# A change to a kernel

A Trainium2 kernel in Tile. Each change is traced through the code before it is run; then its result is given, and at the end why.

## The inputs

From the reference program:

~~~python
D_MODEL = 1024
BATCH = 1
SEQ = 256
DEPTH = 1
HEAD_DIM = 64
N_HEADS_A = 8
N_KV_A = 2
GQA_GROUP = N_HEADS_A // N_KV_A
N_HEADS_B = 8
WIDTH_A = N_HEADS_A * HEAD_DIM
WIDTH_B = N_HEADS_B * HEAD_DIM
KV_WIDTH_A = N_KV_A * HEAD_DIM
IN_WIDTH = WIDTH_A + 2 * KV_WIDTH_A + 3 * WIDTH_B
D_FF = 2816
CONV_WIDTH = 3
GRID_W = 64
ROPE_THETA = 10000.0
ROPE_AXIS_DIM = HEAD_DIM // 2
Q_BLOCK = 128
DIL_BLOCK = 64
DILATED_PATTERNS = ((128, 1), (512, 4), (2048, 16))
NORM_EPS = 1e-6
NEG_INF = -1e30
DEPTH_2 = 2
CTX_LEN = 256
ATT_HEADS = 8
ATT_HEAD_DIM = 64
ATT_QK_DIM = ATT_HEADS * 2 * ATT_HEAD_DIM
ATT_V_DIM = ATT_HEADS * 2 * ATT_HEAD_DIM
ROPE_BASE = 10000.0
ROPE_PAIRS = ATT_HEAD_DIM // 4
SSD_D_INNER = 2 * D_MODEL
SSD_HEAD_DIM = 64
SSD_HEADS = SSD_D_INNER // SSD_HEAD_DIM
SSD_GROUPS = 8
SSD_STATE = 128
SSD_CONV = 5
SSD_CHUNK = 128
SSD_CONV_DIM = SSD_D_INNER + 2 * SSD_GROUPS * SSD_STATE
D_FF_2 = 4 * D_MODEL
N_BRANCH = 2
N_MOD = 6
_drawn_inputs = setup_inputs
def setup_inputs(seed=0):
    out = dict(first_inputs(seed))
    for name, value in second_inputs(seed + 1).items():
        if name != "x":
            out[name + "_2"] = value
    return out
def setup_inputs(seed=0):
    import zlib
    import numpy as np
    out = dict(_drawn_inputs(seed))
    spreads = {}
    factors = {'conv_b': 4.52,
     'norm_mix_g_2': 4.553,
     'conv_b_2': 8.0,
     'ssd_d_2': 8.0,
     'ssd_norm_g_2': 7.683,
     'lambda_q1_2': 4.79,
     'lambda_k1_2': 8.0,
     'lambda_q2_2': 8.0,
     'lambda_k2_2': 8.0,
     'attn_subln_g_2': 8.0}
    for name, (base, spread) in spreads.items():
        noise = np.random.default_rng([zlib.crc32(name.encode()), seed]).standard_normal(out[name].shape)
        drawn = base * np.exp(spread * noise) if base else spread * noise
        out[name] = __import__('jax').numpy.asarray(drawn.astype(out[name].dtype))
    for name, factor in factors.items():
        out[name] = (out[name] * factor).astype(out[name].dtype)
    return out
~~~

## The kernel

This version passes the check below. Parts that the changes do not touch are left out, as marked.

~~~python
# ... lines 1 to 5 stand in the diff
import concourse.tile as tile
from concourse import mybir
from concourse.bass_utils import run_bass_kernel_spmd
F32 = mybir.dt.float32
F32R = mybir.dt.float32r
I32 = mybir.dt.int32
# ... lines 12 to 17 stand in the diff
SEGS = (slice(256, 512), slice(0, 256))
EPS = 1e-6
ADD, SUB, MUL, MIN, MAX = ALU.add, ALU.subtract, ALU.mult, ALU.min, ALU.max
B1_W = {"n1": 8, "n2": 8, "cb": 44, "cw": 132, "qag": 64, "kag": 64, "qbc": 1, "kbc": 1}
B1_O, _o = {}, 0
# ... lines 23 to 36 left out
VEC_N = _o
# ... lines 38 to 43 left out
def bmid(ap, n):
    p, w = ap.shape
    return ap.rearrange("p (o w) -> p o w", o=1).broadcast_to([p, n, w])
def blast(ap, n):
# ... lines 48 to 54 stand in the diff
     [[("ao", 0)], [("ao", 1)], [("o", 2)], [("o", 3)], [], [], [], []]),
)
class Stream:
    def __init__(self, gen):
# ... lines 59 to 64 left out
class Build:
    def __init__(self, tc, aps, es, stop=None):
        self.tc, self.nc, self.a, self.es, self.stop = tc, tc.nc, aps, es, stop
        self.pin = False
    def pool(self, name, bufs=1, space=None, reuse=None, side=None):
        kw = {} if side is None else {"side": side}
        if space is not None:
            kw["space"] = space
        if reuse:
            kw["reuse_waits"] = reuse
        return self.tc.tile_pool(name=name, bufs=bufs, **kw)
    def wload(self, src, nk=8, cols=256):
        nc = self.nc
        raw = self.wraw.tile([P, 8, 256], F32, tag="raw", name="raw")
        nc.sync.dma_start(raw[:, :nk, :cols], src)
        w = []
        for c in range(0, cols, 128):
            hi = self.whl.tile([P, 8, 128], F32R, tag="whi", name="whi")
            lo = self.whl.tile([P, 8, 128], F32R, tag="wlo", name="wlo")
            r = raw[:, :nk, c:c + 128]
            h = hi[:, :nk, :]
            nc.scalar.copy(h, r)
            nc.vector.tensor_tensor(out=lo[:, :nk, :], in0=r, in1=h.bitcast(F32), op=SUB)
            w.append((hi, lo))
        return w
    def wloadB(self, src, pool, bufs):
        nc = self.nc
        raw = self.wraw.tile([P, 8, 256], F32, tag="raw", name="raw")
        nc.sync.dma_start(raw, src)
        hi = pool.tile([P, 8, 256], F32R, tag="whB", name="whB", bufs=bufs)
        lo = pool.tile([P, 8, 256], F32R, tag="wlB", name="wlB", bufs=bufs)
        for c in range(0, 256, 128):
            r, h = raw[:, :, c:c + 128], hi[:, :, c:c + 128]
            nc.scalar.copy(h, r)
            nc.vector.tensor_tensor(out=lo[:, :, c:c + 128], in0=r, in1=h.bitcast(F32), op=SUB)
        return hi, lo
    def mmA_g(self, out, w, m, x, tok, nk=8, k0=0, start=True, stop=True):
        whi, wlo = w[m]
        xhi, xlo = x
        for k in range(nk):
            a, b = whi[:, k, :], wlo[:, k, :]
            xh, xl = xhi(k0 + k, tok), xlo(k0 + k, tok)
# ... lines 107 to 110 left out
    def mmA(self, *args, **kw):
        for _ in self.mmA_g(*args, **kw):
            pass
# ... lines 114 to 117 left out
        for _ in self.mmH_g(*args, **kw):
            pass
    def mmB_g(self, out, w, x, tok, ks=range(8), start=True):
        whi, wlo = w
        xhi, xlo = x
        kw = dict(skip_group_check=len(ks) < 8)
        for k in ks:
            xh, xl = xhi(k, tok), xlo(k, tok)
            self.mmul(out, xh, whi[:, k, :], start=start and k == 0, stop=False, **kw)
            self.mmul(out, xh, wlo[:, k, :], start=False, stop=False, **kw)
            self.mmul(out, xl, whi[:, k, :], start=False, stop=k == 7, **kw)
            yield 3 * 256
    def mmB(self, *args, **kw):
        for _ in self.mmB_g(*args, **kw):
            pass
    def split(self, hi, lo, src):
        nc = self.nc
        nc.scalar.copy(hi, src)
        nc.vector.tensor_tensor(out=lo, in0=src, in1=hi.bitcast(F32), op=SUB)
    def rsqrt(self, v, pool, n, tag="nw"):
        nc = self.nc
        p = v.shape[0]
        ti = pool.tile([p, n], F32, tag=tag + "t", name="nwt")
        y = pool.tile([p, n], F32, tag=tag + "y", name="nwy")
        nc.vector.tensor_scalar(out=ti.bitcast(I32), in0=v.bitcast(I32), scalar1=1, scalar2=None,
                                op0=ALU.arith_shift_right)
        nc.vector.tensor_scalar(out=y.bitcast(I32), in0=ti.bitcast(I32), scalar1=-1.0,
                                scalar2=float(0x5F3759DF), op0=MUL, op1=ADD)
        for _ in range(3):
            nc.vector.tensor_tensor(out=ti, in0=y, in1=y, op=MUL)
            nc.vector.scalar_tensor_tensor(out=ti, in0=ti, scalar=-0.5, in1=v, op0=MUL, op1=MUL)
            nc.vector.scalar_tensor_tensor(out=y, in0=ti, scalar=1.5, in1=y, op0=ADD, op1=MUL)
        return y
    def fnorm(self, src, kts, n, dim, pool):
        nc = self.nc
        pool = self.cp
        acc = pool.tile([P, n], F32, tag="sqa", name="sqa")
        for i, k in enumerate(kts):
            if i == 0:
                nc.scalar.activation(out=acc, in_=src(k), func=AF.Square)
            else:
# ... lines 159 to 172 stand in the diff
        y = pool.tile([P, nt], F32, tag=f"nty{nt}", name="nty")
        nc.vector.tensor_scalar(out=ti.bitcast(I32), in0=v.bitcast(I32), scalar1=1, scalar2=None,
                                op0=ALU.arith_shift_right)
        nc.vector.tensor_scalar(out=y.bitcast(I32), in0=ti.bitcast(I32), scalar1=-1.0,
                                scalar2=float(0x5F3759DF), op0=MUL, op1=ADD)
        for c in (-3.0, -12.0, -768.0):
            for t in range(nt):
                o = slice(t, t + 1)
                nc.vector.tensor_scalar(out=ti[:, o], in0=y[:, o], scalar1=y[:, o], scalar2=v[:, o], op0=MUL, op1=MUL)
            for t in range(nt):
                o = slice(t, t + 1)
                nc.vector.scalar_tensor_tensor(out=y[:, o], in0=ti[:, o], scalar=c, in1=y[:, o], op0=ADD, op1=MUL)
        dg = pool.tile([P, n], F32, tag=f"ndg{nt}", name="ndg")
        pr = self.psC.tile([P, 512], F32, tag="C", name="psr")
        for t in range(nt):
            o = slice(t * P, (t + 1) * P)
            nc.vector.tensor_scalar(out=dg[:, o], in0=self.con("ident"), scalar1=y[:, t:t + 1], scalar2=-1.0 / 8192,
                                    op0=MUL, op1=MUL)
            self.mmul(pr[:, o], self.one1, dg[:, o], start=True, stop=True)
        return pr[:, :n]
# ... lines 193 to 195 left out
    def v1(self, k, i=0, n=None):
        o = B1_O[k] + i
        return self.vb1[:, o:o + (B1_W[k] if n is None else n)]
# ... lines 199 to 201 left out
    def setup(self):
        nc, a, es = self.nc, self.a, self.es
        cp = self.cp = es.enter_context(self.pool("const"))
        self.wraw = es.enter_context(self.pool("wraw", 3))
        self.hp = es.enter_context(self.pool("hp"))
        self.dr = es.enter_context(self.pool("dr", space=DRAM))
        self.mm = es.enter_context(self.pool("mm", 3, space=PSUM))
        self.psA = es.enter_context(self.pool("psA", 2, space=PSUM))
        self.psB = es.enter_context(self.pool("psB", 1, space=PSUM))
        self.psC = es.enter_context(self.pool("psC", 1, space=PSUM))
        self.psD = es.enter_context(self.pool("psD", 1, space=PSUM))
        self.cons = cp.tile([P, CON_N], F32, name="cons")
        self.vecs = cp.tile([P, VEC_N], F32, name="vecs")
        self.one1 = cp.tile([P, P], F32, name="one1")
        nc.vector.memset(self.one1, 1.0)
    def hview(self, hi, lo):
        return (lambda k, t: hi[:, k, t], lambda k, t: lo[:, k, t])
    def transpose(self, out, in_):
        n = in_.shape[0]
        i = self.nc.tensor.transpose(out, in_, self.con("ident")[:n, :n])
        if self.pin:
            self.tc.keep_in_program_order(i)
    def mmul(self, *args, **kw):
        i = self.nc.tensor.matmul(*args, **kw)
        if self.pin:
            self.tc.keep_in_program_order(i)
# ... lines 228 to 234 stand in the diff
        nc.scalar.activation(out=th, in_=cT, func=AF.Tanh, scale=0.5)
        ch = wk.tile([P, 16], F32, name="chalf")
        nc.vector.tensor_scalar(out=ch, in0=cT, scalar1=0.5, scalar2=None, op0=MUL)
        nc.vector.scalar_tensor_tensor(
            out=cs[:, :, 0:2], in0=th.rearrange("p (k r) -> p k r", r=2), scalar=1.0,
            in1=ch.rearrange("p (k r) -> p k r", r=2), op0=ADD, op1=MUL)
        self.mod = [cp.tile([P, 48, 2], F32, name=f"mod{l}") for l in range(2)]
    def ada(self, l, j, pool):
        for _ in self.ada_g(l, j, pool, (self.psD, "D")):
            pass
    def ada_g(self, l, j, pool, psum, pend=None):
        nc = self.nc
        ps = psum[0].tile([P, 512], F32, tag=psum[1], name="psada")
        for i in range(2):
            raw = pool.tile([P, 8, 256], F32, tag="araw", name="araw", bufs=2)
            nc.sync.dma_start(raw, self.a["ada"][l, 2 * j + i])
            for kk in range(2):
                for q in range(4):
                    self.mmul(ps[32 * q:32 * q + 32, i * 256:(i + 1) * 256], self.cs[:, 2 * q + kk, :],
                                     raw[:, 2 * q + kk, :], start=kk == 0, stop=kk == 1,
                                     skip_group_check=True)
                yield 1024
        sb = pool.tile([P, 512], F32, tag="adasb", name="adasb")
        nc.scalar.copy(sb, ps)
        def later():
            pt = psum[0].tile([P, 512], F32, tag=psum[1], name="psadat")
            for i in range(4):
                self.transpose(pt[:, i * 128:(i + 1) * 128], sb[:, i * 128:(i + 1) * 128])
            m = self.mod[l][:, 4 * j:4 * j + 4, :]
            nc.vector.tensor_reduce(
                out=m, in_=pt.rearrange("p (t q r) -> p t r q", t=4, q=4)[:, :, 0:2, :], axis=AX.X, op=ADD)
            nc.vector.tensor_tensor(out=m, in0=m, in1=blast(self.vec(f"adab{l}", 4 * j, 4), 2), op=ADD)
        if pend is None:
            later()
        else:
            pend.append(later)
    def modcoef(self, l, which, g, col):
        nc = self.nc
        t = self.cp.tile([P, 8], F32, tag=f"A{which}{col}", name="Acoef")
        nc.vector.scalar_tensor_tensor(out=t, in0=self.mod[l][:, which * 8:which * 8 + 8, col], scalar=1.0,
                                       in1=g, op0=ADD, op1=MUL)
        return t
    def block1(self, xl, xc):
        nc, a = self.nc, self.a
        S = 256
# ... lines 280 to 287 stand in the diff
            raw = self.wraw.tile([P, 8, 256], F32, tag="raw", name="raw")
            wkv = [wf.tile([P, 8, 256], F32R, tag=n, name=n, bufs=2) for n in ("whB", "wlB")]
            for q in range(2):
                ks = slice(4 * q, 4 * q + 4)
# ... lines 292 to 334 stand in the diff
                for x in range(2):
                    nc.vector.tensor_tensor(out=gs[:, :, 32 * x:32 * x + 32],
# ... lines 337 to 346 stand in the diff
                    pend.pop(0)()
            def b4(ap, n):
                return ap.rearrange("p t (o d) -> p t o d", o=1).broadcast_to([P, 2, n, ap.shape[2]])
            def h64(ap):
# ... lines 351 to 374 stand in the diff
                        if t == 1 and i == 4:
                            flush()
                        yield n
                return ps
            def turn4(y, dst, scale=None):
                pt = self.mm.tile([P, 512], F32, tag="mm", name="ptq")
                for i in range(2):
                    for t in range(2):
                        self.transpose(pt[:, i * 256 + t * 128:i * 256 + t * 128 + 128], y[:, t, i * 128:(i + 1) * 128])
                p3 = pt.rearrange("p (i t) -> p i t", i=2)
                if scale is None:
                    nc.scalar.copy(dst, p3)
                else:
                    nc.scalar.activation(out=dst, in_=p3, func=AF.Identity, scale=scale)
            ready = set()
            def qk_g(ci, nm, q):
                ps = yield from products(ci)
                ps = ps.rearrange("p (t h d) -> p t h d", t=2, h=4)
                rs = hstat(ps, 4)
                if nm == "qa":
                    y = rope(ps, 4, tabs["q"])
                    nc.vector.tensor_scalar(out=sq8[:, :, 4 * q:4 * q + 4], in0=rs, scalar1=0.125, scalar2=None, op0=MUL)
# ... lines 397 to 403 stand in the diff
                          None if nm == "qa" else self.v1(nm + "c"))
                    ready.add((nm, q))
                pend.append(later)
            def v_g(ci, q):
                ps = yield from products(ci)
                for t in range(2):
                    nc.scalar.activation(out=vB[:, t, q * 256:(q + 1) * 256], in_=ps[:, t * 256:(t + 1) * 256], func=AF.Identity,
                                         scale=rt[:, t:t + 1])
                ready.add(("vb", q))
            def kv():
                p3 = pskv.rearrange("p (t c) -> p t c", t=2)
                for t in range(2):
                    nc.scalar.activation(out=vA[:, t, :], in_=p3[:, t, 128:], func=AF.Identity, scale=rt[:, t:t + 1])
# ... lines 417 to 423 stand in the diff
            mix = {"a": [wk.tile([P, 4, S], F32R, name="m" + n) for n in ("hi", "lo")]}
            sm, o, ss = {}, {}, {}
            for grp in "ab":
                sm[grp] = wk.tile([P, 2, 8], F32, name="sm" + grp)
                o[grp] = wk.tile([P, 2, 8, 64], F32, tag="o", name="o" + grp, bufs=2)
                ss[grp] = wk.tile([P, 2, 2], F32, name="ss" + grp)
            po = {}
            def scores(grp, h):
                j, rows = h // 2, slice(64 * (h % 2), 64 * (h % 2) + 64)
                q_, k_ = (qT["qa"][rows, j, :], qT["ka"][rows, h // 4, :]) if grp == "a" else (qT["qb"][rows, j, :], qT["kb"][rows, j, :])
                ps = self.psA.tile([P, 512], F32, tag="A", name="pss")
# ... lines 435 to 448 stand in the diff
                    src, sc = pr, [1.0, 1.0]
                for t in range(2):
                    nc.scalar.activation(out=pr[:, t, :], in_=src[:, t, :], func=AF.Exp, scale=sc[t],
                                         bias=mx[:, t:t + 1], accum_out=sm[grp][:, t, h:h + 1])
                return pr
            def turn(pr):
                pt = self.psB.tile([P, 512], F32, tag="B", name="ptp")
# ... lines 456 to 462 stand in the diff
                q, hh = h // 4, h % 4
                if hh == 0:
                    po[grp, q] = (self.psC if q == 0 else self.psD).tile([P, 512], F32, tag="CD"[q], name="po")
                ps = po[grp, q]
                for t in range(2):
                    for kt in range(2):
                        v = vA[:, kt, q * 64:(q + 1) * 64] if grp == "a" else vB[:, kt, h * 64:(h + 1) * 64]
                        self.mmul(ps[:, t * 256 + hh * 64:t * 256 + hh * 64 + 64], pT[:, kt, t * 128:(t + 1) * 128], v,
                                  start=kt == 0, stop=kt == 1, skip_group_check=True)
                if hh == 3:
                    hs = slice(4 * q, 4 * q + 4)
                    s = sm[grp][:, :, hs]
# ... lines 475 to 481 stand in the diff
                    v = wk.tile([P, 2], F32, name="mv" + grp)
                    nc.vector.tensor_tensor(out=v, in0=ss[grp][:, :, 0], in1=ss[grp][:, :, 1], op=ADD)
                    nc.vector.tensor_scalar(out=v, in0=v, scalar1=1.0 / 512, scalar2=EPS, op0=MUL, op1=ADD)
                    r = self.rsqrt(v, wk, 2, tag="mr" + grp)
                    og = wk.tile([P, 512], F32, tag="og", name="og")
                    nc.sync.dma_start(og, a["oab"]["ab".index(grp)])
                    for t in range(2):
                        v = o[grp][:, t].rearrange("p h d -> p (h d)")
                        nc.vector.scalar_tensor_tensor(out=v, in0=v, scalar=r[:, t:t + 1], in1=og, op0=MUL, op1=MUL)
            def mixed(grp):
                if grp == "b":
# ... lines 493 to 499 stand in the diff
                                           o[grp][:, t].rearrange("p h d -> p (h d)")[:, (2 * i + m) * 128:(2 * i + m + 1) * 128])
                    self.split(mhi[:, 2 * i:2 * i + 2], mlo[:, 2 * i:2 * i + 2], pt.rearrange("p (m t) -> p m t", m=2))
            wo, pso = {}, {}
            def wout_g(c, half):
                if half == 0:
                    w = self.wloadB(a["w_out"][c], wf, 2)
                    wo[c] = [[v[:, :, m * 128:(m + 1) * 128] for v in w] for m in range(2)]
                    pso[c] = self.mm.tile([P, 512], F32, tag="mm", name="psx")
                for m in range(2):
                    for k in range(4 * half, 4 * half + 4):
                        whi, wlo = wo[c][m]
                        out = pso[c][:, m * 256:(m + 1) * 256]
                        xh, xl_ = [v[:, k - 4 * half, :S] for v in mix["ab"[half]]]
                        self.mmul(out, whi[:, k, :], xh, start=k == 0 and m == 0, stop=False, skip_group_check=True)
# ... lines 514 to 540 stand in the diff
            n, prs, pts = len(units), {}, {}
            steps = B1_STEP
            for i in range(n + 2):
                step = steps[i] * 256
# ... lines 545 to 549 left out
                if i > 1:
                    grp, h = units[i - 2]
                    while grp == "b" and ("vb", h // 4) not in ready:
                        bg.run(1)
                    weigh(grp, h, pts.pop(i - 2))
                bg.run(step)
                if 0 < i <= n:
                    pts[i - 1] = turn(prs.pop(i - 1))
# ... lines 558 to 592 stand in the diff
                for i in range(2):
                    self.mmA(us[i], w, i, hx, tk)
                for i, u in enumerate(us):
                    ci = 2 * m + i
                    y = wk.tile([P, S], F32, tag=f"cy{i}", name="cy", bufs=4)
                    nc.scalar.activation(out=y, in_=u, func=AF.Identity, scale=self.v1("cw", 44 + ci, 1),
                                         bias=self.v1("cb", ci, 1))
                    nc.vector.scalar_tensor_tensor(out=y[:, 1:], in0=u[:, :S - 1], scalar=self.v1("cw", ci, 1),
                                                   in1=y[:, 1:], op0=MUL, op1=ADD)
                    nc.vector.scalar_tensor_tensor(out=y[:, :S - 1], in0=u[:, 1:], scalar=self.v1("cw", 88 + ci, 1),
                                                   in1=y[:, :S - 1], op0=MUL, op1=ADD)
                    ys.append(y)
                nc.scalar.activation(out=ys[0], in_=ys[0], func=AF.Gelu_apprx_tanh)
                nc.vector.tensor_tensor(out=ys[0], in0=ys[0], in1=ys[1], op=MUL)
                self.split(ghi[:, m, :], glo[:, m, :], ys[0])
            gx = self.hview(ghi, glo)
            h0 = self.new_h()
            self.mix_h(0, xc, 1, wk, h0)
            for c in range(4):
                ps = [self.mm.tile([P, 512], F32, tag="mm", name=f"psd{m}") for m in range(2)]
# ... lines 613 to 631 left out
    def mix_h(self, l, x, col, wk, h):
        A = self.modcoef(l, 1, self.vec(f"nmix{l}"), col)
        self.modulated(wk, x, 256 * col, A, lambda k: self.mod[l][:, k, col:col + 1], *h)
    def new_h(self):
        return (self.hp.tile([P, 8, 512], F32R, tag="hhi", name="hhi"), self.hp.tile([P, 8, 512], F32R, tag="hlo", name="hlo"))
    def dt_part(self, l, hx):
        nc, a = self.nc, self.a
        with ExitStack() as es:
            wk = es.enter_context(self.pool("dtw", reuse="tile"))
            w = self.wload(a["w_dt"][l], cols=128)
            ps = self.mm.tile([P, 512], F32, tag="mm", name="psdt")
            self.mmH(ps, w, 0, hx, SEGS)
            T = lambda n: wk.tile([64, 512], F32, name=n)
            v, e, w1, q, dtT = T("dv"), T("de"), T("dw"), T("dq"), T("dtT")
# ... lines 646 to 663 left out
            cp = self.cp
# ... lines 665 to 667 left out
            pt = self.psB.tile([P, 512], F32, tag="B", name="ptdt")
# ... lines 669 to 683 left out
            pt = self.psB.tile([P, 512], F32, tag="B", name="ptcs")
# ... lines 685 to 694 left out
    def attention(self, l, hx, NQ):
# ... lines 696 to 699 left out
        with ExitStack() as es:
# ... lines 701 to 719 left out
                t1 = wk.tile([P, 256], F32, tag="rt", name="rt", bufs=2)
# ... lines 721 to 725 left out
            half = lambda c: slice(64 * c, 64 * c + 64)
            lat, ctx = slice(0, 256), slice(256, 512)
            def v_g(p, t2s):
                if p not in Vs:
                    Vs[p] = (wk.tile([P, 4, 256], F32, tag="V", name="V", bufs=2), self.wloadB(a["w_v"][l, p], wk, 1))
                V, w = Vs[p]
                for t2 in t2s:
                    ps = self.mm.tile([P, 512], F32, tag="mm", name="psv2")
                    for t in range(2):
                        tt = 2 * t2 + t
                        yield from self.mmB_g(ps[:, t * 256:(t + 1) * 256], w, hx, slice(tt * 128, (tt + 1) * 128))
                    nc.scalar.copy(V[:, 2 * t2:2 * t2 + 2, :], ps.rearrange("p (a b) -> p a b", a=2))
            def qk_g(h):
# ... lines 739 to 752 left out
                ps = self.mm.tile([P, 512], F32, tag="mm", name="psk2")
# ... lines 754 to 757 left out
                ps = self.mm.tile([P, 512], F32, tag="mm", name="psq2")
# ... lines 759 to 774 left out
            def scores(h, us):
# ... lines 776 to 782 left out
                pr = []
                for c in range(2):
                    ps = self.psA.tile([P, 512], F32, tag="A", name="pss2")
                    pt_ = wk.tile([P, 512], F32, tag=f"pr{c}", name="pr2", bufs=2)
                    mx = wk.tile([P, 2], F32, tag=f"mx{c}", name="mx2", bufs=2)
# ... lines 788 to 810 left out
                pT = wk.tile([P, 4, 128], F32, tag="pT", name="pT2", bufs=2)
# ... lines 812 to 825 left out
                junk = wk.tile([P, 128], F32, tag="junk", name="junk")
# ... lines 827 to 884 left out
        tq = slice(0, NQ)
# ... lines 886 to 895 left out
            ps = self.mm.tile([P, 512], F32, tag="mm", name="psao")
# ... lines 897 to 902 left out
        tq = slice(0, NQ)
        w = self.wload(self.a["w_" + g][l, c])
        for m in range(2):
            ps = self.mm.tile([P, 512], F32, tag="mm", name="ps" + g)
# ... lines 907 to 912 left out
    def fill_g(self, l, jobs, hx, att, NQ, wk, tags=("th", "th")):
        for job, c in jobs:
# ... lines 915 to 918 left out
    def ssd(self, l, hx, NQ, att):
        nc, a = self.nc, self.a
        lat_only = NQ == 256
        tq = slice(0, NQ)
        self.yd = None if lat_only else self.dr.tile([8, P, 512], F32, tag="yd", name="yd")
        ys = []
        SQ = self.ssq = self.cp.tile([P, 512], F32, tag="ssq", name="ssq")
        with ExitStack() as es:
# ... lines 927 to 948 left out
                ps = self.mm.tile([P, 512], F32, tag="mm", name="psB")
                yield from self.mmA_g(ps, w, 0, hx, slice(0, 512))
                conv(ps, 512, 16 + g, BT)
                ps = self.mm.tile([P, 512], F32, tag="mm", name="psC")
# ... lines 953 to 958 left out
                    ps = self.mm.tile([P, 512], F32, tag="mm", name="psxs")
# ... lines 960 to 966 left out
                    ps = self.mm.tile([P, 512], F32, tag="mm", name="psz")
# ... lines 968 to 1064 left out
                    py = self.psA.tile([P, 512], F32, tag="A", name="psy")
# ... lines 1066 to 1129 left out
            self.pin = False
        return ys
    def ysplit(self, l, kt, hi, lo, y):
        nc = self.nc
        gv = self.vec(f"ssdg{l}", kt, 1)
        nc.scalar.activation(out=hi, in_=y, func=AF.Identity, scale=gv)
        nc.vector.scalar_tensor_tensor(out=lo, in0=y, scalar=gv, in1=hi.bitcast(F32), op0=MUL, op1=SUB)
    def merge_mlp(self, l, hx, ys, NQ, xsrc, es_x, es_op):
        nc, a = self.nc, self.a
        last = l == 1
        tq = slice(0, NQ)
        cols = range(NQ // 256)
        segs = (tq,) if last else SEGS
        xp = es_x.enter_context(self.pool(f"x{l + 1}", reuse="tile", side="right"))
        xs = []
        for col in cols:
            t = xp.tile([P, 8, 256], F32, name=f"x{l}{col}")
            nc.sync.dma_start(t, xsrc[col])
            xs.append(t)
        with ExitStack() as es:
            wk = es.enter_context(self.pool("mg", reuse="tile"))
# ... lines 1151 to 1157 stand in the diff
                for kt in range(8):
                    t = wk.tile([P, 512], F32, tag="yr", name="yr", bufs=3)
                    nc.sync.dma_start(t, self.yd[kt])
                    self.ysplit(l, kt, yh[:, kt, :], yl[:, kt, :], t)
                    ys[kt] = (yh[:, kt, :], yl[:, kt, :])
            yx = (lambda k, t: ys[k][0][:, t], lambda k, t: ys[k][1][:, t])
            for c in range(4):
                ps = [self.mm.tile([P, 512], F32, tag="mm", name="psso") for _ in range(2)]
                for i, kh in enumerate((1, 0)):
                    w = self.wload(a["w_so"][l, c, kh])
                    for m in range(2):
                        self.mmA(ps[m][:, tq], w, m, yx, tq, k0=8 * kh, start=i == 0, stop=i == 1)
                    if l == 0:
                        self.ada(0, 4 + 2 * c + i, wk)
# ... lines 1172 to 1179 left out
            ms = []
# ... lines 1181 to 1185 left out
            mx = (lambda k, t: ms[k][0][:, t], lambda k, t: ms[k][1][:, t])
# ... lines 1187 to 1193 left out
                        ps = self.mm.tile([P, 512], F32, tag="mm", name="pso")
# ... lines 1195 to 1199 left out
        with ExitStack() as es:
            wk = es.enter_context(self.pool("mlp", reuse="tile"))
            h = self.new_h()
            for t in segs:
                col = t.start // 256
                A = self.modcoef(l, 4, self.vec(f"nmlp{l}"), col)
                self.modulated(wk, xs[col], 256 * col, A, lambda k, col=col: self.mod[l][:, 24 + k, col:col + 1], *h)
            hx = self.hview(*h)
# ... lines 1208 to 1212 left out
                        ps = self.mm.tile([P, 512], F32, tag="mm", name="psm1")
# ... lines 1214 to 1229 left out
                        ps = self.mm.tile([P, 512], F32, tag="mm", name="psm2")
# ... lines 1231 to 1249 left out
    def layer(self, l, xs, h, es_x, es_new):
        nc = self.nc
        NQ = 512 if l == 0 else 256
        with ExitStack() as es:
            self.mix_h(l, xs[0], 0, es.enter_context(self.pool("ph", reuse="tile")), h)
        hx = self.hview(*h)
# ... lines 1256 to 1269 left out
    def run(self):
# ... lines 1271 to 1274 left out
        xl = xp.tile([P, 8, 256], F32, name="xl")
        self.vb1 = xp.tile([P, B1_N], F32, name="vb1")
        nc.scalar.dma_start(self.vb1, a["vb1"])
        xc = xp.tile([P, 8, 256], F32, name="xc")
# ... lines 1279 to 1287 left out
        xs, _ = self.layer(1, xs, h, ex1, ex2)
# ... lines 1289 to 1297 left out
def pack_vecs(i):
# ... lines 1299 to 1301 left out
    b1 = np.zeros((P, B1_N), np.float32)
# ... lines 1303 to 1330 left out
def constants():
# ... lines 1332 to 1344 left out
    rope1 = np.concatenate([v[:, ROPE1].reshape(2, P, 64).transpose(1, 0, 2).reshape(P, 128) for v in (c, s_)], 1).astype(np.float32)
# ... lines 1346 to 1376 left out
    d["w_in"] = wtile(i["w_in"][:, cols.reshape(-1)])
    d["oab"] = np.stack([np.broadcast_to(i[n][None], (P, 512)) for n in ("outa_norm_g", "outb_norm_g")])
    d["w_out"] = wtile(i["w_out"])
    wu = i["w_up"].reshape(1024, 2, 22, 128).transpose(0, 2, 1, 3).reshape(1024, 5632)
    d["w_up"] = wtile(wu)
    d["w_down"] = wtile(i["w_down"])
    d["ada"] = np.stack([wtile(i["ada_w_2"][l]) for l in range(2)])
    w = i["w_in_2"]
    L = lambda f: np.stack([f(l) for l in range(2)])
    q, k, v, z, xs, B, C, dt, ga, gs = (w[:, :, a:b] for a, b in (
        (0, 1024), (1024, 2048), (2048, 3072), (3072, 5120), (5120, 7168), (7168, 8192), (8192, 9216),
        (9216, 9280), (9280, 10304), (10304, 11328)))
# ... lines 1389 to 1397 left out
    ks = lambda m: (lambda t: t.reshape(t.shape[0], P, -1, 8, 256).transpose(0, 2, 1, 3, 4))(wtile(m))
# ... lines 1399 to 1415 left out
~~~

## The check

Each version is built for the chip and then run in the instruction-level simulator with its race detector on. The run must end, and the outputs must be finite and agree with the reference within bounds. A version can fail by a data race, a semaphore race, a deadlock, NaN or inf, wrong values, a read of memory that it has not written, or a refusal by the build. The simulator fills memory that was never written with NaN and refuses most reads of bytes that still belong to an earlier tile. Tile gives a tile its slot at its first write; tiles of one tag take their slots in the order in which the code first writes them, while other ready work may be reordered; a deadlock over slots is found when the kernel is built.

## Change 1, to the kernel above

~~~diff
--- before.py
+++ after.py
@@ -1,5 +1,6 @@
 import math
 from contextlib import ExitStack
+from itertools import islice
 import numpy as np
 import concourse.bacc as bacc
 import concourse.bass as bass
@@ -12,6 +13,7 @@
 AF = mybir.ActivationFunctionType
 ALU = mybir.AluOpType
 AX = mybir.AxisListType
+ENG = mybir.EngineType
 PSUM = bass.MemoryType.PSUM
 DRAM = bass.MemoryType.DRAM
 P = 128
@@ -48,7 +50,7 @@
     p, w = ap.shape
     return ap.rearrange("p (w o) -> p w o", o=1).broadcast_to([p, w, n])
 ROPE1 = np.arange(64).reshape(2, 2, 16).transpose(1, 0, 2).reshape(-1)
-B1_STEP = [7] * 12 + [5] * 6
+B1_STEP = [7] * 12 + [3.2] * 6
 PLAN = (
     ([("gs", 0), ("gs", 1), ("gs", 2)], [[("o", 0)], [("o", 1)], [("o", 2)], [("o", 3)], [], [], [], [("gs", 3)]]),
     ([("gs", 0), ("gs", 1), ("gs", 2), ("gs", 3), ("ga", 0), ("ga", 1)],
@@ -159,14 +161,15 @@
                 sq = pool.tile([P, n], F32, tag="sq", name="sq", bufs=2)
                 nc.scalar.activation(out=sq, in_=src(k), func=AF.Square)
                 nc.vector.tensor_tensor(out=acc, in0=acc, in1=sq, op=ADD)
-        return self.rstd(acc, n, dim, pool)
-    def rstd(self, acc, n, dim, pool):
+        return self.rstd([acc], n, dim, pool)
+    def rstd(self, accs, n, dim, pool):
         nc = self.nc
         nt = n // P
         ps = self.psC.tile([P, 512], F32, tag="C", name="psn")
         for t in range(nt):
-            self.mmul(ps[:, t:t + 1], acc[:, t * P:(t + 1) * P], self.one1[:, :1], start=True, stop=True,
-                             skip_group_check=True)
+            for i, acc in enumerate(accs):
+                self.mmul(ps[:, t:t + 1], acc[:, t * P:(t + 1) * P], self.one1[:, :1], start=i == 0, stop=i == len(accs) - 1,
+                          skip_group_check=True)
         v = pool.tile([P, nt], F32, tag=f"nv{nt}", name="nv")
         nc.vector.tensor_scalar(out=v, in0=ps[:, :nt], scalar1=1.0 / dim, scalar2=EPS, op0=MUL, op1=ADD)
         ti = pool.tile([P, nt], F32, tag=f"nti{nt}", name="nti")
@@ -228,7 +231,8 @@
     def ada_start(self, wk):
         nc, a, cp = self.nc, self.a, self.cp
         cT = wk.tile([P, 16], F32, name="cT")
-        nc.scalar.dma_start(cT, a["cc"])
+        nc.sync.dma_start(cT, a["cc"])
+        nc.sync.dma_start(self.vecs, a["vecs"])
         self.cs = cs = cp.tile([P, 8, 32], F32, name="csil")
         nc.vector.memset(cs, 0.0)
         th = wk.tile([P, 16], F32, name="cth")
@@ -280,8 +284,10 @@
         tk = slice(0, S)
         self.pin = True
         with ExitStack() as es:
-            wk = es.enter_context(self.pool("b1", reuse="tile"))
-            wf = es.enter_context(self.pool("wf"))
+            wk = es.enter_context(self.pool("b1", reuse="tile", side="right"))
+            wf = es.enter_context(self.pool("wf", side="right"))
+            ea = es.enter_context(ExitStack())
+            wa = ea.enter_context(self.pool("b1a", reuse="tile"))
             hhi = self.hp.tile([P, 8, 512], F32R, tag="hhi", name="hhi")
             hlo = self.hp.tile([P, 8, 512], F32R, tag="hlo", name="hlo")
             hx = self.hview(hhi, hlo)
@@ -292,43 +298,50 @@
                 nc.sync.dma_start(xl[:, ks, :], a["x"][:, ks, :])
                 nc.sync.dma_start(raw[:, ks, :], a["w_in"][2, :, ks, :])
             acc = self.cp.tile([P, S], F32, tag="sqa", name="sqa")
-            for q in range(2):
-                for k in range(4 * q, 4 * q + 4):
-                    g, h = self.v1("n1", k, 1), hhi[:, k, tk]
-                    nc.scalar.activation(out=h, in_=xl[:, k, :], func=AF.Identity, scale=g)
-                    nc.vector.scalar_tensor_tensor(out=hlo[:, k, tk], in0=xl[:, k, :], scalar=g, in1=h.bitcast(F32),
-                                                   op0=MUL, op1=SUB)
-                ks = slice(4 * q, 4 * q + 4)
-                self.split(wkv[0][:, ks, :], wkv[1][:, ks, :], raw[:, ks, :])
+            def squares(ks):
+                for k in ks:
+                    x = xl[:, k, :]
+                    if k == 0:
+                        nc.vector.tensor_tensor(out=acc, in0=x, in1=x, op=MUL)
+                    else:
+                        sq = self.cp.tile([P, S], F32, tag="sq", name="sq", bufs=2)
+                        nc.vector.tensor_tensor(out=sq, in0=x, in1=x, op=MUL)
+                        nc.vector.tensor_tensor(out=acc, in0=acc, in1=sq, op=ADD)
             pskv = self.mm.tile([P, 512], F32, tag="mm", name="pskv")
-            for q in range(2):
-                for t in range(2):
-                    for _ in self.mmB_g(pskv[:, t * 256:(t + 1) * 256], wkv, hx, slice(t * 128, (t + 1) * 128), range(4 * q, 4 * q + 4), t == 0):
-                        pass
-            for k in range(8):
-                if k == 0:
-                    nc.scalar.activation(out=acc, in_=xl[:, k, :], func=AF.Square)
-                else:
-                    sq = self.cp.tile([P, S], F32, tag="sq", name="sq", bufs=2)
-                    nc.scalar.activation(out=sq, in_=xl[:, k, :], func=AF.Square)
-                    nc.vector.tensor_tensor(out=acc, in0=acc, in1=sq, op=ADD)
+            with self.tc.manual_schedule(engines={ENG.DVE, ENG.Activation}):
+                for q in range(2):
+                    ks = slice(4 * q, 4 * q + 4)
+                    for k in range(4 * q, 4 * q + 4):
+                        g, h = self.v1("n1", k, 1), hhi[:, k, tk]
+                        nc.scalar.activation(out=h, in_=xl[:, k, :], func=AF.Identity, scale=g)
+                        nc.vector.scalar_tensor_tensor(out=hlo[:, k, tk], in0=xl[:, k, :], scalar=g, in1=h.bitcast(F32),
+                                                       op0=MUL, op1=SUB)
+                    if q == 0:
+                        squares(range(4))
+                    self.split(wkv[0][:, ks, :], wkv[1][:, ks, :], raw[:, ks, :])
+                    if q == 1:
+                        squares(range(4, 8))
+                    for t in range(2):
+                        for _ in self.mmB_g(pskv[:, t * 256:(t + 1) * 256], wkv, hx, slice(t * 128, (t + 1) * 128),
+                                            range(4 * q, 4 * q + 4), t == 0):
+                            pass
             pn = self.psC.tile([P, 512], F32, tag="C", name="pst")
             for t in range(2):
                 self.mmul(pn[:, t:t + 1], acc[:, t * 128:(t + 1) * 128], self.one1[:, :1], start=True, stop=True,
                           skip_group_check=True)
-            rv = wk.tile([P, 2], F32, name="rv")
+            rv = wa.tile([P, 2], F32, name="rv")
             nc.vector.tensor_scalar(out=rv, in0=pn[:, :2], scalar1=1.0 / 1024, scalar2=EPS, op0=MUL, op1=ADD)
-            rt = self.rsqrt(rv, wk, 2, tag="rt")
-            rve = wk.tile([P, 2], F32, name="rve")
+            rve = wa.tile([P, 2], F32, name="rve")
             nc.vector.tensor_scalar(out=rve, in0=rv, scalar1=EPS, scalar2=None, op0=MUL)
-            rp = wk.tile([P, 256], F32, name="rp")
-            nc.scalar.dma_start(rp, a["rope1"])
+            rt = self.rsqrt(rv, wa, 2, tag="rt")
+            rp = wa.tile([P, 256], F32, name="rp")
+            w1 = self.wloadB(a["w_in"][0], wf, 2)
+            nc.sync.dma_start(rp, a["rope1"])
             nc.sync.dma_start(self.cons, a["cons"])
-            nc.sync.dma_start(self.vecs, a["vecs"])
             tabs = {}
             for nm, g in (("q", "qag"), ("k", "kag")):
-                gc = wk.tile([P, 2, 64], F32, name="gc" + nm)
-                gs = wk.tile([P, 2, 64], F32, name="gs" + nm)
+                gc = wa.tile([P, 2, 64], F32, name="gc" + nm)
+                gs = wa.tile([P, 2, 64], F32, name="gs" + nm)
                 gv = self.v1(g)
                 nc.vector.tensor_tensor(out=gc, in0=rp[:, :128].rearrange("p (t d) -> p t d", t=2),
                                         in1=bmid(gv, 2), op=MUL)
@@ -337,10 +350,10 @@
                                             in0=rp[:, 128:].rearrange("p (t d) -> p t d", t=2)[:, :, 32 * x:32 * x + 32],
                                             in1=bmid(gv[:, 32 - 32 * x:64 - 32 * x], 2), op=MUL)
                 tabs[nm] = (gc, gs)
-            qT = {nm: wk.tile([P, n, S], F32, name="T" + nm) for nm, n in (("qa", 4), ("qb", 4), ("kb", 4), ("ka", 2))}
-            vA = wk.tile([P, 2, 128], F32, name="vA")
-            vB = wk.tile([P, 2, 512], F32, name="vB")
-            sq8 = wk.tile([P, 2, 8], F32, name="sq8")
+            qT = {nm: wa.tile([P, n, S], F32, name="T" + nm) for nm, n in (("qa", 4), ("qb", 4), ("kb", 4), ("ka", 2))}
+            vA = wa.tile([P, 2, 128], F32, name="vA")
+            vB = wa.tile([P, 2, 512], F32, name="vB")
+            sq8 = wa.tile([P, 2, 8], F32, name="sq8")
             pend = []
             def flush():
                 while pend:
@@ -351,24 +364,24 @@
                 p, t, h = ap.shape
                 return ap.rearrange("p t (h o) -> p t h o", o=1).broadcast_to([p, t, h, 64])
             def hstat(ps, n):
-                sq = wk.tile([P, 2, 4, 64], F32, tag="hsq", name="hsq", bufs=2)[:, :, :n]
+                sq = wa.tile([P, 2, 4, 64], F32, tag="hsq", name="hsq", bufs=2)[:, :, :n]
                 nc.scalar.activation(out=sq, in_=ps, func=AF.Square)
-                ms = wk.tile([P, 2, n], F32, tag=f"hms{n}", name="hms", bufs=2)
+                ms = wa.tile([P, 2, n], F32, tag=f"hms{n}", name="hms", bufs=2)
                 nc.vector.tensor_reduce(out=ms, in_=sq, axis=AX.X, op=ADD)
                 nc.vector.scalar_tensor_tensor(out=ms, in0=ms, scalar=1.0 / 64, in1=blast(rve, n), op0=MUL, op1=ADD)
-                return self.rsqrt(ms.rearrange("p t h -> p (t h)"), wk, 2 * n, tag=f"hn{n}").rearrange("p (t h) -> p t h", t=2)
+                return self.rsqrt(ms.rearrange("p t h -> p (t h)"), wa, 2 * n, tag=f"hn{n}").rearrange("p (t h) -> p t h", t=2)
             def rope(ps, n, tab):
                 gc, gs = tab
-                y = wk.tile([P, 2, 4, 64], F32, tag="hy", name="hy", bufs=2)[:, :, :n]
+                y = wa.tile([P, 2, 4, 64], F32, tag="hy", name="hy", bufs=2)[:, :, :n]
                 nc.vector.tensor_tensor(out=y, in0=ps, in1=b4(gc, n), op=MUL)
-                y2 = wk.tile([P, 2, 4, 64], F32, tag="hy2", name="hy2")[:, :, :n]
+                y2 = wa.tile([P, 2, 4, 64], F32, tag="hy2", name="hy2")[:, :, :n]
                 for x in range(2):
                     nc.vector.tensor_tensor(out=y2[:, :, :, 32 * x:32 * x + 32], in0=ps[:, :, :, 32 - 32 * x:64 - 32 * x],
                                             in1=b4(gs[:, :, 32 * x:32 * x + 32], n), op=MUL)
                 nc.vector.tensor_tensor(out=y, in0=y, in1=y2, op=ADD)
                 return y
             def products(ci):
-                w = self.wloadB(a["w_in"][ci], wf, 2)
+                w = self.wloadB(a["w_in"][ci], wf, 2) if ci else w1
                 ps = self.mm.tile([P, 512], F32, tag="mm", name="psqk")
                 for t in range(2):
                     for i, n in enumerate(self.mmB_g(ps[:, t * 256:(t + 1) * 256], w, hx, slice(t * 128, (t + 1) * 128))):
@@ -397,7 +410,7 @@
                 else:
                     if nm == "qb":
                         nc.vector.tensor_scalar(out=rs, in0=rs, scalar1=0.125, scalar2=None, op0=MUL)
-                    y = wk.tile([P, 2, 4, 64], F32, tag="hy", name="hy", bufs=2)
+                    y = wa.tile([P, 2, 4, 64], F32, tag="hy", name="hy", bufs=2)
                     nc.vector.tensor_tensor(out=y, in0=ps, in1=h64(rs), op=MUL)
                 def later():
                     turn4(y.rearrange("p t h d -> p t (h d)"), qT[nm][:, 2 * q:2 * q + 2, :],
@@ -417,7 +430,7 @@
                 ps = p3[:, :, :128].rearrange("p t (h d) -> p t h d", h=2)
                 rs = hstat(ps, 2)
                 y = rope(ps, 2, tabs["k"])
-                yd = wk.tile([P, 2, 2, 2, 64], F32, tag="hy2", name="yd")
+                yd = wa.tile([P, 2, 2, 2, 64], F32, tag="hy2", name="yd")
                 for i in range(2):
                     nc.vector.tensor_tensor(out=yd[:, :, :, i, :], in0=y, in1=h64(rs), op=MUL)
                 pend.append(lambda: turn4(yd.rearrange("p t b i d -> p t (b i d)"), qT["ka"]))
@@ -435,14 +448,14 @@
                 s3 = ps.rearrange("p (t k) -> p t k", t=2)
                 for t in range(2):
                     self.mmul(s3[:, t, :], q_[:, t * 128:(t + 1) * 128], k_, start=True, stop=True)
-                pr = wk.tile([P, 2, 256], F32, tag="pr", name="pr", bufs=3)
-                mx = wk.tile([P, 2], F32, tag="mx", name="mx", bufs=3)
+                pr = wa.tile([P, 2, 256], F32, tag="pr", name="pr", bufs=3)
+                mx = wa.tile([P, 2], F32, tag="mx", name="mx", bufs=3)
                 if grp == "a":
                     nc.vector.tensor_reduce(out=mx, in_=s3, axis=AX.X, op=MAX, negate=True)
                     nc.vector.tensor_tensor(out=mx, in0=mx, in1=sq8[:, :, h], op=MUL)
                     src, sc = s3, [sq8[:, t, h:h + 1] for t in range(2)]
                 else:
-                    bt = wk.tile([P, 2, 256], F32, tag="bt", name="bt", bufs=2)
+                    bt = wa.tile([P, 2, 256], F32, tag="bt", name="bt", bufs=2)
                     nc.sync.dma_start(bt, a["alibi"][h])
                     nc.vector.tensor_tensor(out=pr, in0=s3, in1=bt, op=ADD)
                     nc.vector.tensor_reduce(out=mx, in_=pr, axis=AX.X, op=MAX, negate=True)
@@ -456,7 +469,7 @@
                 for kt in range(2):
                     for t in range(2):
                         self.transpose(pt[:, kt * 256 + t * 128:kt * 256 + t * 128 + 128], pr[:, t, kt * 128:(kt + 1) * 128])
-                pT = wk.tile([P, 2, 256], F32, tag="pT", name="pT", bufs=2)
+                pT = wa.tile([P, 2, 256], F32, tag="pT", name="pT", bufs=2)
                 nc.scalar.copy(pT, pt.rearrange("p (a b) -> p a b", a=2))
                 return pT
             def weigh(grp, h, pT):
@@ -475,7 +488,7 @@
                     nc.vector.reciprocal(out=s, in_=s)
                     nc.vector.tensor_tensor(out=o[grp][:, :, hs], in0=ps.rearrange("p (t h d) -> p t h d", t=2, h=4), in1=h64(s), op=MUL)
                     for t in range(2):
-                        junk = wk.tile([P, 256], F32, tag="hsq", name="junk", bufs=2)
+                        junk = wk.tile([P, 256], F32, tag="junk", name="junk")
                         nc.scalar.activation(out=junk, in_=o[grp][:, t, hs].rearrange("p h d -> p (h d)"), func=AF.Square,
                                              accum_out=ss[grp][:, t, q:q + 1])
                 if h == 7:
@@ -493,7 +506,7 @@
                     mix["b"] = [self.hp.tile([P, 8, 512], F32R, tag="h" + n, name="m" + n) for n in ("hi", "lo")]
                 mhi, mlo = [v[:, :, :S] for v in mix[grp]]
                 for i in range(2):
-                    pt = self.mm.tile([P, 512], F32, tag="mm", name="ptm")
+                    pt = (self.mm if grp == "a" else self.psA).tile([P, 512], F32, tag="mm" if grp == "a" else "A", name="ptm")
                     for m in range(2):
                         for t in range(2):
                             self.transpose(pt[:, m * 256 + t * 128:m * 256 + t * 128 + 128],
@@ -514,27 +527,20 @@
                         self.mmul(out, whi[:, k, :], xl_, start=False, stop=False, skip_group_check=True)
                         self.mmul(out, wlo[:, k, :], xh, start=False, stop=k == 7, skip_group_check=True)
                         yield 768
-                if half == 1:
-                    nc.vector.tensor_tensor(out=xl[:, 2 * c:2 * c + 2, :], in0=pso[c].rearrange("p (m t) -> p m t", m=2),
-                                            in1=xl[:, 2 * c:2 * c + 2, :], op=ADD)
             def stream():
+                ad = (n for j in range(4) for n in self.ada_g(0, j, wk, (self.mm, "mm"), pend))
                 yield from qk_g(0, "qa", 0)
                 yield from qk_g(1, "qa", 1)
-                yield from qk_g(3, "qb", 0)
-                yield from qk_g(5, "kb", 0)
-                yield from v_g(7, 0)
-                yield from qk_g(4, "qb", 1)
-                yield from qk_g(6, "kb", 1)
-                yield from v_g(8, 1)
+                for job in ((qk_g, 3, "qb", 0), (qk_g, 5, "kb", 0), (v_g, 7, 0), (qk_g, 4, "qb", 1), (qk_g, 6, "kb", 1), (v_g, 8, 1)):
+                    yield from job[0](*job[1:])
+                    yield from islice(ad, 2)
                 flush()
-                for j in range(2):
-                    yield from self.ada_g(0, j, wk, (self.mm, "mm"), pend)
+                yield from wout_g(0, 0)
+                yield from ad
+                yield from wout_g(1, 0)
                 flush()
-                for c in range(2):
-                    yield from wout_g(c, 0)
             bg = Stream(stream())
             kv()
-            nc.sync.dma_start(xc, a["ctx"])
             self.ada_start(wk)
             units = [(g, h) for g in "ab" for h in range(8)]
             need = {("a", 0): [("qa", 0)], ("a", 4): [("qa", 1)], ("b", 0): [("qb", 0), ("kb", 0)], ("b", 4): [("qb", 1), ("kb", 1)]}
@@ -558,35 +564,52 @@
                 if i == 10:
                     mixed("a")
                 bg.run(step)
+            ea.close()
+            self.whl = self.es.enter_context(self.pool("whl", 4, reuse="tile"))
+            w23 = [self.wload(a["w_out"][c]) for c in (2, 3)]
             bg.run(1e9)
             mixed("b")
+            mx = [lambda k, t, i=i: mix["ab"[k // 4]][i][:, k % 4, t] for i in range(2)]
+            ew = self.es.enter_context(ExitStack())
+            wq = ew.enter_context(self.pool("sq2", reuse="tile"))
+            sqs = []
             for c in range(4):
-                if c > 1:
-                    for _ in wout_g(c, 0):
+                if c < 2:
+                    for _ in wout_g(c, 1):
                         pass
-                for _ in wout_g(c, 1):
-                    pass
+                    ps = pso[c]
+                else:
+                    ps = self.mm.tile([P, 512], F32, tag="mm", name="psx")
+                    for m in range(2):
+                        self.mmA(ps[:, m * 256:(m + 1) * 256], w23[c - 2], m, mx, tk)
+                x2 = xl[:, 2 * c:2 * c + 2, :]
+                nc.vector.tensor_tensor(out=x2, in0=ps.rearrange("p (m t) -> p m t", m=2), in1=x2, op=ADD)
+                sq = wq.tile([P, 2, S], F32, tag="sq2", name="sq2", bufs=3)
+                nc.scalar.activation(out=sq, in_=x2, func=AF.Square)
+                sqs.append(sq)
+                if c in (1, 2):
+                    nc.vector.tensor_tensor(out=sqs[0], in0=sqs[0], in1=sq, op=ADD)
         if self.stop == "mix":
             return
-        self.pin = False
-        self.whl = self.es.enter_context(self.pool("whl", 4, reuse="tile"))
+        ups = [self.wload(a["w_up"][m]) for m in range(2)]
+        r = self.rstd([sqs[0][:, 0], sqs[0][:, 1], sqs[3][:, 0], sqs[3][:, 1]], S, 1024, self.cp)
+        ew.close()
         with ExitStack() as es:
             wk = es.enter_context(self.pool("ffn", reuse="tile"))
-            for j in (2, 3):
-                self.ada(0, j, wk)
+            nc.sync.dma_start(xc, a["ctx"])
             hhi = self.hp.tile([P, 8, 512], F32R, tag="hhi", name="hhi")
             hlo = self.hp.tile([P, 8, 512], F32R, tag="hlo", name="hlo")
             hx = self.hview(hhi, hlo)
-            r = self.fnorm(lambda k: xl[:, k, :], range(8), S, 1024, wk)
             for k in range(8):
                 t = wk.tile([P, S], F32, tag="ht", name="ht", bufs=2)
                 nc.vector.scalar_tensor_tensor(out=t, in0=xl[:, k, :], scalar=self.v1("n2", k, 1), in1=r,
                                                op0=MUL, op1=MUL)
                 self.split(hhi[:, k, tk], hlo[:, k, tk], t)
+            self.pin = False
             ghi = wk.tile([P, 22, S], F32R, name="ghi")
             glo = wk.tile([P, 22, S], F32R, name="glo")
             for m in range(22):
-                w = self.wload(a["w_up"][m])
+                w = self.wload(a["w_up"][m]) if m > 1 else ups[m]
                 ps = self.mm.tile([P, 512], F32, tag="mm", name="psu")
                 ys = []
                 us = [ps[:, i * 256:(i + 1) * 256] for i in range(2)]
@@ -1151,7 +1174,7 @@
             thg = wk.tile([P, 8, NQ], F32, name="thg")
             for k in range(8):
                 nc.sync.dma_start(thg[:, k, :], self.gsd[k])
-            r = self.rstd(self.ssq[:, tq], NQ, 2048, wk)
+            r = self.rstd([self.ssq[:, tq]], NQ, 2048, wk)
             if self.yd is not None:
                 yh = self.hp.tile([P, 8, 512], F32R, tag="hhi", name="yh")
                 yl = self.hp.tile([P, 8, 512], F32R, tag="hlo", name="yl")
~~~

### Trace

1. Hunks in order.
 - Imports: `islice`, `ENG`. `B1_STEP` tail 5 to 3.2, still 18 entries.
 - `rstd` takes a list of `accs` and accumulates them in one column of psC. Callers in `fnorm` and `merge_mlp` are wrapped.
 - `ada_start`: `cT` and `vecs` load on sync.
 - `block1`: `wk`, `wf` go to side right; new left pool `wa` ("b1a"). The head runs under `manual_schedule` for DVE and Activation, with squares on DVE.
 - `w1` prefetch; `rp` on sync; `rve` ahead of `rt`; many `wk` tiles become `wa`; `junk` gets its own `wk` tag.
 - `mixed("b")` uses psA. `wout_g` loses its add. `stream` spreads four `ada_g` between jobs.
 - Tail: `ea.close()`, `whl` opened early, `w23`, new "sq2" pool, `ups`, `xc` load moved.

2. Head. Do the two pinned engine orders and the PE order form a cycle? For q=0, ACT runs four scaled copies then the raw copy. DVE runs four `hlo` ops, the squares of k=0..3, then the split subtraction. PE then runs k=0..3 for both t. Each DVE op needs only an ACT op or DMA issued earlier. `acc` is written by k==0 before the first add; `sq` has two slots freed by DVE adds. q=1 repeats with k=4..7, its squares after the split subtraction. PE waits on them, and neither waits on PE. The order is acyclic. In pskv, only t=0,k=0 has start; t=1 uses other columns whose bits that start cleared, so it overwrites first, as the Trainium skill's PSUM page describes.

3. Who writes moved data? `vecs` is loaded in `ada_start`, called before the unit loop; its use `self.vec(f"adab{l}", ...)` first comes in a flush inside the loop. `rv` is written before both `rve` and `rsqrt`. `xc` is loaded at the top of the ffn block and first read by `self.mix_h(0, xc, 1, wk, h0)`. All written first.

4. `stream` and the ada generator. Each `ada_g` yields twice, so `ad` yields 8 in all; `islice(ad, 2)` after six jobs.
 - After qb0: ada0, two yields, its PSUM still held.
 - After kb0: resume copies sb0, appends later0, starts ada1.
 - After vb0: sb1, ada2 start... correction: resume copies sb1, appends later1, then ada2 begins. later0 was flushed within that job at t=1,i=4.
 - After qb1: sb2, ada3. After kb1: sb3, later3, end. vb1's flush runs later3.
 Tag `adasb` has one slot: sb1 follows later0's transposes, sb2 follows later1, sb3 follows later2. No sb is overwritten early, and no wait points forward.

5. Do the three mm slots deadlock with PE pinned? In vb0's mid-job flush: ada1 holds one, psqk7 holds one, ptq(kb0) takes the third. later0's psadat then needs ptq's slot, freed by an ACT copy that needs no later PE work. The same holds in kb1: ada3, psqk, then ptq(qb1) and psadat in turn. When bg pauses, at most ada plus psqk are live, so `mixed("a")` at i=10 gets the third slot for each `ptm` in turn. At the end pso0, pso1 hold two; psx of c=2 takes the third; c=3 takes pso0's after its add. `mixed("b")` is on psA, whose score tiles are all consumed. It closes by counting.

6. Can `wout_g` read `mix["a"]` before it is written? A job is 16 yields of 768, i.e. 48 units. At i=8 `need` requires vb0's flush; i=8 and 9 add about 14 units, and vb0's finish is required at i=10 before `mixed("a")`. The `wout_g` call lies three jobs later (qb1, kb1, vb1). `need` for ("b",4) requires vb1's flush only at i=12, after `mixed("a")`. Safe.

7. Does anything use `wa` after `ea.close()`? The loop ends with unit 15 weighed. Units 12 onward demand ("vb",1), so `v_g(8,1)`, the last writer of vB and reader of `rt`, is finished, and qk laters were flushed within it. What remains in bg is `wout_g`, with wf, raw, mix and mm. `mixed("b")` reads `o` (wk), writes hp. `junk` stays in wk, under its own tag. No surviving user.

8. `whl` over wa's bytes, reuse "tile". `w23` takes all four whi and wlo slots and two of three raws. Its copies wait for wa releases, whose PE readers were emitted earlier than any remaining `wout_g` matmul, so the third or freed raw serves `wout_g`. `ups` needs w23's slots, freed by the c=2,3 mmA calls emitted before it; m=2 of the ffn waits on ups[0]. No cycle.

9. Values in the tail. `mx` picks `mix["ab"[k // 4]][i][:, k % 4, t]` with i bound: k=0 to a,0; k=4 to b,0; k=7 to b,3, matching `wout_g`'s `k - 4 * half`. `w23[c - 2]` split at column 128 matches `wo`'s halves. For c=0,1, half 1 completes k=4..7, and the add now follows. sqs: c=0 slot 0, c=1 slot 1 added into sqs[0], c=2 slot 2 added; c=3 reuses a freed one. The four accs are sqs[0] m=0,1 (c=0..2) and sqs[3] m=0,1: eight blocks, 1024 rows. In `rstd`, column t finishes its four matmuls before t+1 starts, so the bank-wide bit clear loses no sum.

10. Pool nesting and space. Left: wa closes, then whl, then sq2, then sq2 closes, then ffn: last-in first-out. Right: wk, wf close with the block. b1's old tiles are split between wk and wa, adding about 1 KiB for `junk`. whl (32 KiB) plus sq2 (6 KiB) is below wa, of which qT alone is 14 KiB, with hsq, hy, hy2, pr, bt, pT, vB and vA reaching about 45 KiB. The full total cannot be formed.

11. Operands. The DVE square reads SBUF twice from the same partitions. The residual add has one PSUM input. `sq` reads SBUF. Does `r` in psC survive the h loop? The next psC tile comes after it, in `mix_h`. `hhi` in the ffn waits for mix b's last mmA read, ahead in PE order. All legal.

12. Weighing. No printed line yields a fault. The riskiest new access is whl's write over wa's memory, closed by `reuse="tile"` and by all wa users preceding `ea.close()`; the next is mm occupancy with ada held across jobs, closed by the count in step 5. `manual_schedule` has no printed definition and leaves some doubt. The forecast is a pass.

Verdict before the run: it passes the check (chance of passing: 77 in 100).

### Result

The version deadlocked.

~~~text
DeadlockException: Deadlock detected!
Tile raw_1747 (needed by I-1748, InstDMACopy from kernel.py::81) is waiting for a slot of tag 'raw' (without tag= or offset=, a tile's tag is its name) of pool 'wraw' (bufs=3); all of that tag's slots are held by raw_1536, raw_1546, raw_1737.
Tile adasb_1442 (needed by I-1443, InstTensorCopy from kernel.py::262) is waiting for a slot of tag 'adasb' (without tag= or offset=, a tile's tag is its name) of pool 'b1' (bufs=1); all of that tag's slots are held by adasb_1390.
Tile psadat_1488 (needed by I-1489, InstMatmult from kernel.py::224) is waiting for a slot of tag 'mm' of pool 'mm' (bufs=3); all of that tag's slots are held by psada_1392, psx_1332, psx_1452.
If the tiles on a line above must be live at the same time, raise bufs= for their tag or give some of them another tag.
  line 1433, in kernel: with tile.TileContext(nc) as tc:
~~~

## Trying a fix

Each `ada_g` yields once per `kk`, four times in all, so `ad` yields 16. Six calls of `islice(ad, 2)` take only 12, against step 4's count of 8. The third `ada_g` therefore finishes after `wout_g(0, 0)` has taken `psx_1332`. It writes `adasb_1390` and queues its `later`. The fourth fills `psada_1392`, whose copy needs `adasb_1442`. Then `wout_g(1, 0)` takes `psx_1452`, and only now does the flush ask for `psadat_1488`. All three mm slots are held: `psada_1392` waits for `adasb`, which waits for that flush's transposes. `raw_1747` queues behind the stalled PE. A repair must end `ad` before both `psx` tiles are live. Six slices of three cover 16 yields without extra memory; a second `adasb` slot would cost space.

~~~diff
--- before.py
+++ after.py
@@ -534,5 +534,5 @@
                 for job in ((qk_g, 3, "qb", 0), (qk_g, 5, "kb", 0), (v_g, 7, 0), (qk_g, 4, "qb", 1), (qk_g, 6, "kb", 1), (v_g, 8, 1)):
                     yield from job[0](*job[1:])
-                    yield from islice(ad, 2)
+                    yield from islice(ad, 3)
                 flush()
                 yield from wout_g(0, 0)
~~~

The sixth slice now exhausts `ad`; flushes inside vb0, qb1 and vb1 and the one after the jobs each turn one `adasb` before the next copy. At most one psada, one psqk and one turning tile hold mm, and later two psx tiles leave a slot free. The stream's total length is unchanged. The remaining risk is a fault hidden so far, in `whl` over `wa` or in the space total; a pass is more likely. Chance of passing: 77 in 100.

The patched version passed the check.

The run confirms that ending `ad` before `wout_g` opens its tiles cures the deadlock; the patched version was not run on a chip. It gives up the ada work between the two `wout_g` calls; `yield from ad` there and the second `flush()` are now idle. "A repair must end `ad`" is too strong: a `flush()` after each yield of the remaining `ad`, or a second `adasb` slot, would also break the cycle, though neither was run.

## Why change 1 failed

A tile's slot returns only after its last use, and pinned PE work stays in program order. A deferred consumer that frees a one-slot tile must therefore find its own PSUM slot without waiting for matmuls written later, or for a copy that itself waits for that one-slot tile. Before the change each `flush()` of ada work came before `wout_g` opened its long-lived accumulators, so at most an ada sum and a turning tile shared `mm` there.

On a chip. The build stops while the instructions are being ordered, so no program exists and nothing reaches a chip.

The trace in hindsight. Step 4 went wrong: "Each `ada_g` yields twice, so `ad` yields 8 in all". The indentation of `yield 1024` shows one yield per `kk`, for both values of `i`. In the failing version j=0 ran over qb0 and kb0, j=1 over vb0 and qb1, j=2 over kb1 and vb1, and j=3 was left for `yield from ad`. The step's "no wait points forward" falls with the count.

Step 5 built on it: "At the end pso0, pso1 hold two" omits the ada sum in the third slot, and its flush cases pair the wrong tiles.

Step 6 counts one `bg.run(step)` per iteration where the loop has three, so i=8 and 9 ask for 42 units and not 14. Its conclusion stands if `Stream.run`, whose body is left out, spends about its argument, since at least vb1 then still lies before `wout_g`.

Step 7's "What remains in bg is `wout_g`" is not supported by the message: psadat_1488 is numbered before raw_1536 and raw_1546, which look like `w23`, so the whole stream seems to have been written before `w23`.

The lines `yield from ad` and the second `flush()` would have been idle under the trace's count, a sign worth testing. Step 12's forecast rested on step 5.

To carry over. When a generator is interleaved with `islice`, count its yields from the indentation of each `yield`, and list what is still held at each resume. Where a deferred consumer frees a one-slot tile, check that its own PSUM slot can be free while long-lived accumulators from the same tag are open.
